# A change to a kernel

A Trainium2 kernel in Tile. Each change is traced through the code before it is run; then its result is given, and at the end why.

## The inputs

From the reference program:

~~~python
D_MODEL = 1024
BATCH = 1
SEQ = 512
DEPTH = 1
N_MEM = 256
NSA_WIDTH = D_MODEL // 2
HG_WIDTH = D_MODEL - NSA_WIDTH
NSA_HEAD_DIM = 64
NSA_HEADS = NSA_WIDTH // NSA_HEAD_DIM
NSA_KV_GROUPS = 2
NSA_HPG = NSA_HEADS // NSA_KV_GROUPS
CMP_BLOCK = 32
CMP_STRIDE = 16
CMP_HIDDEN = 256
SEL_BLOCK = 64
SEL_TOP_N = 16
WINDOW = 512
Q_BLOCK = 128
FORCE_BONUS = 1.0e4
HG_KEY_DIM = 128
HG_VAL_DIM = 128
HG_HEADS = HG_WIDTH // HG_VAL_DIM
HG_CHUNK = 64
XA_HEADS = 4
XA_HEAD_DIM = D_MODEL // XA_HEADS
MOE_GROUPS = 4
MOE_EXPERTS_PER_GROUP = 8
MOE_N_EXPERTS = MOE_GROUPS * MOE_EXPERTS_PER_GROUP
MOE_TOP_K = 2
MOE_D_FF = 512
MOE_BLOCK = 128
DEEPNORM_ALPHA = (2.0 * DEPTH) ** 0.25
DEEPNORM_BETA = (8.0 * DEPTH) ** -0.25
LN_EPS = 1e-5
RMS_EPS = 1e-6
NEG_INF = -1e30
NSA_Q_COLS = NSA_HEADS * NSA_HEAD_DIM
NSA_KV_COLS = NSA_KV_GROUPS * NSA_HEAD_DIM
NSA_GATE_COLS = NSA_HEADS * 3
HG_QF_COLS = HG_HEADS * HG_KEY_DIM
HG_IV_COLS = HG_HEADS * HG_VAL_DIM
~~~

The reference program's inputs, by name, type and shape:

~~~text
x: float32 [1, 512, 1024]
mem: float32 [1, 256, 1024]
w_in: float32 [1, 1024, 3352]
cmp_pe_k: float32 [1, 32, 64]
cmp_pe_v: float32 [1, 32, 64]
cmp_w1_k: float32 [1, 2048, 256]
cmp_w2_k: float32 [1, 256, 64]
cmp_w1_v: float32 [1, 2048, 256]
cmp_w2_v: float32 [1, 256, 64]
nsa_norm_g: float32 [1, 512]
hg_lb_logits: float32 [2, 512]
hg_norm_g: float32 [1, 128]
w_out: float32 [1, 1024, 1024]
ln1_g: float32 [1, 1024]
ln1_b: float32 [1, 1024]
xa_wq: float32 [1, 1024, 1024]
xa_wk: float32 [1, 1024, 1024]
xa_wv: float32 [1, 1024, 1024]
xa_wo: float32 [1, 1024, 1024]
ln2_g: float32 [1, 1024]
ln2_b: float32 [1, 1024]
moe_w_group: float32 [1, 1024, 4]
moe_b_group: float32 [1, 4]
moe_w_expert: float32 [1, 1024, 32]
moe_b_expert: float32 [1, 32]
moe_w_gate: float32 [1, 32, 1024, 512]
moe_w_up: float32 [1, 32, 1024, 512]
moe_w_down: float32 [1, 32, 512, 1024]
ln3_g: float32 [1, 1024]
ln3_b: float32 [1, 1024]
~~~

## The kernel

This version passes the check below. Parts that the changes do not touch are left out, as marked.

~~~python
from contextlib import ExitStack
from itertools import zip_longest
import numpy as np
import concourse.bacc as bacc
import concourse.bass as bass
import concourse.tile as tile
from concourse import mybir
from concourse.bass_utils import run_bass_kernel_spmd
F32 = mybir.dt.float32
F32R = mybir.dt.float32r
BF16 = mybir.dt.bfloat16
I32 = mybir.dt.int32
U8 = mybir.dt.uint8
AF = mybir.ActivationFunctionType
OP = mybir.AluOpType
AX = mybir.AxisListType
P = 128
S = 512
D = 1024
NT = S // P
KD = D // P
NEG = -1e30
ALPHA = 2.0 ** 0.25
LN_EPS = 1e-5
RMS_EPS = 1e-6
NE = 32
SLOTS = 2 * S
# ... lines 28 to 30 left out
NOWHERE = 65536.0
FITS = "a block starts below the number of token-expert pairs, 1024"
def body(ctx, tc, A, out):
    nc = tc.nc
    V, SC, PO, PE, SP = nc.vector, nc.scalar, nc.gpsimd, nc.tensor, nc.sync
    const = ctx.enter_context(tc.tile_pool(name="const", bufs=1))
# ... lines 37 to 40 left out
    soft = cA.enter_context(tc.tile_pool(name="soft", bufs=2))
    strm = cA.enter_context(tc.tile_pool(name="strm", bufs=3))
    one = cA.enter_context(tc.tile_pool(name="one", bufs=1))
# ... lines 44 to 46 left out
    def slot(tag, name, shape, dt=F32):
# ... lines 48 to 51 left out
    def bank(name, tag=None):
        if tag is None:
            tag = ("ps", "pj", "ps", "ph", "ps", "pj", "ps", "ph")[turn[0] % 8]
            turn[0] += 1
        return psum.tile([P, 512], F32, name=name, tag=tag, bufs=BANKS[tag])
    def f(ap):
        return ap.bitcast(F32)
    def mm(o, l, r, start, stop):
        PE.matmul(o, l, r, start=start, stop=stop, skip_group_check=True)
# ... lines 61 to 64 left out
    def parts(hi, lo, src, scale=None):
# ... lines 66 to 76 left out
    PO.iota(jmp, pattern=[[1, P]], base=0, channel_multiplier=-1, allow_small_or_imprecise_dtypes=True)
    ident = const.tile([P, P], F32, name="ident")
    V.tensor_scalar(ident, jmp, 0.0, None, op0=OP.is_equal)
    identb = cna.tile([P, P], BF16, name="identb")
    V.tensor_scalar(identb, jmp, 0.0, None, op0=OP.is_equal)
    maskb = cna.tile([P, P], BF16, name="maskb")
    V.tensor_scalar(maskb, jmp, 0.0, NEG, op0=OP.is_gt, op1=OP.mult)
    before = const.tile([P, P], BF16, name="before")
    V.tensor_scalar(before, jmp, 0.0, None, op0=OP.is_gt)
    ones = cna.tile([P, P], F32, name="ones")
    PO.memset(ones, 1.0)
    epsr = const.tile([P, 2], F32, name="epsr")
# ... lines 89 to 132 left out
        for _ in proj_parts(ws, rhs, outs):
# ... lines 134 to 143 left out
    def halves_of_banks(name, n, tag=None):
        bs = [bank(name, tag) for _ in range(n // 2)]
# ... lines 146 to 184 left out
    ps = bank("pssm")
# ... lines 186 to 222 left out
    w1 = []
    for jq, tg in enumerate(("r0", "r1", "r2", "x1")):
        w1.append(slot(tg, f"w1{jq}", [2, 4, 256]))
        for s, nm in enumerate(("k", "v")):
# ... lines 227 to 231 left out
    bs, os_ = halves_of_banks("psv", NT)
# ... lines 233 to 239 left out
    ps = bank("psg2")
# ... lines 241 to 244 left out
    SC.activation(G, G, AF.Exp, scale=-1.0)
    V.tensor_scalar(G, G, 1.0, None, op0=OP.add)
# ... lines 247 to 259 left out
    w2 = []
    for s, nm in enumerate(("k", "v")):
# ... lines 262 to 274 left out
    V.tensor_scalar(hu, hu, 0.044715, 1.0, op0=OP.mult, op1=OP.add)
    V.tensor_tensor(hu, hu, hid, OP.mult)
    V.tensor_scalar(hu, hu, -20.0, None, op0=OP.max)
    SC.activation(hu, hu, AF.Exp, scale=-2.0 * float(np.sqrt(2.0 / np.pi)))
    V.tensor_scalar(hu, hu, 1.0, None, op0=OP.add)
    V.reciprocal(hu, hu)
    V.tensor_tensor(hid, hid, hu, OP.mult)
    ps = bank("pshT", "ph")
    for c in range(2):
        PE.transpose(ps[:, c * P:(c + 1) * P], hid[:, c * P:(c + 1) * P], ident)
    hT = spare[:, 256:512].rearrange("p (c t) -> p c t", t=P)
# ... lines 286 to 289 left out
    ps = bank("pskc", "ph")
# ... lines 291 to 294 left out
    for hh in range(8):
# ... lines 296 to 301 left out
        ps = bank("psvc", "ph")
# ... lines 303 to 308 left out
    PO.iota(cval, pattern=[[P, NT], [-16, 32]], base=-31, channel_multiplier=1, allow_small_or_imprecise_dtypes=True)
    V.tensor_scalar(cval, cval, 0.0, None, op0=OP.is_ge)
# ... lines 311 to 315 left out
        ps = bank("psct", "ph")
# ... lines 317 to 320 left out
    for i in range(NT):
        ps = bank("psc2", "ph")
# ... lines 323 to 325 left out
        st = soft.tile([P, 3, 8], F32, name="sct")
# ... lines 327 to 337 left out
        ps = bank("psc3", "ph")
# ... lines 339 to 344 left out
    def nsa_pair(hp, fill=None):
# ... lines 346 to 348 left out
        for b in range(2):
            for r in range(2):
                h = 2 * hp + r
                Pt = soft.tile([P, 1280], F32, name="Pt")
                st = soft.tile([P, 3, 4], F32, name="st")
                for i in range(NT):
# ... lines 355 to 362 left out
                    SC.activation(Pt[:, offp[i]:offp[i] + n], ps[:, 0:n], AF.Exp, bias=st[:, 0, i:i + 1],
                                  accum_out=st[:, 1, i:i + 1])
# ... lines 365 to 368 left out
                for i in range(NT):
                    n = (i + 1) * P
                    V.tensor_scalar(Pt[:, offp[i]:offp[i] + n], Pt[:, offp[i]:offp[i] + n], st[:, 2, i:i + 1], None,
                                    op0=OP.mult)
                PT = soft.tile([P, 1280], F32, name="PT", bufs=3)
                for js in ((0,), (1, 3), (2,)):
                    ps = bank("pspt", "ps")
                    c = 0
                    for j in js:
                        for i in range(j, NT):
                            t = PE.transpose(ps[:, c:c + P], Pt[:, offp[i] + j * P:offp[i] + (j + 1) * P], ident)
                            if fill and i == 0:
                                tc.keep_in_program_order(t)
                            c += P
                    o0 = offt[js[0]]
                    (V.tensor_copy if js[0] == 1 else SC.copy)(PT[:, o0:o0 + c], ps[:, 0:c])
                PTs[r] = PT
                yield
            for j in range(NT):
                for r in range(2):
                    n = (NT - j) * P
                    mm(oT[r * 64:(r + 1) * 64, j * P:S], VN[:, j, b * P + g * 64:b * P + g * 64 + 64],
                       PTs[r][:, offt[j]:offt[j] + n], b == 0 and j == 0, False)
        mm(oT, VC[:, g, hp % 2, :], PcT[:, g, :], False, True)
        SC.copy(ON[:, hp, :], oT)
    Q0 = slot("x0", "Q0", [4, S])
    F_ = slot("r0", "F", [4, S])
    K_ = slot("r1", "K", [4, S])
    def hgrn_f():
        for c in range(2):
            pf = [bank("psf", "pj") for _ in range(2)]
            proj_T(ws, x_rhs, pf)
            hs = slice(2 * c, 2 * c + 2)
            for n in range(2):
                V.tensor_scalar(K_[:, 2 * c + n, :], pf[n], -43.0, None, op0=OP.max)
            SC.activation(K_[:, hs], K_[:, hs], AF.Exp, scale=-1.0)
            SC.activation(K_[:, hs], K_[:, hs], AF.Ln, bias=1.0)
            SC.activation(K_[:, hs], K_[:, hs], AF.Exp, scale=-1.0)
            for n in range(2):
# ... lines 408 to 410 left out
                V.tensor_scalar(K_[:, h], K_[:, h], lb[:, 1, h:h + 1], -1.0, op0=OP.subtract, op1=OP.mult)
    def hgrn_q():
        for c in range(2):
            pf = [bank("psq", "pj") for _ in range(2)]
            proj_T(ws, x_rhs, pf)
            for n in range(2):
                SC.copy(Q0[:, 2 * c + n], pf[n])
    HI = slot("r4", "HI", [NT, 512])
    def hgrn_i():
        for c in range(2):
            bs, os_ = halves_of_banks("psi", NT, "pj")
            proj_N(ws, x_lhs, os_)
            for n in range(2):
                SC.copy(HI[:, 2 * n:2 * n + 2, c * 256:(c + 1) * 256], bs[n].rearrange("p (i c) -> p i c", c=256))
    KL = K_
    OH = Q0
    def hgrn_head(h):
        ATT = cna.tile([P, 1280], F32, name="ATT", bufs=2)
        AD = ATT[:, 0:S].rearrange("p (a t) -> p a t", t=P)
        PO.memset(AD, 0.0)
        def level_out(n, lhs, rhs):
            ps = bank("psl", "ph")
            for a in range(4):
                ts = slice(a * P, (a + 1) * P)
                mm(ps[:, ts], lhs[:, ts], rhs[:, ts], a == 0, a == 3)
            V.copy_predicated(AD, lm[:, n, :].unsqueeze(1).to_broadcast([P, 4, P]),
# ... lines 437 to 440 left out
        for n in range(7):
# ... lines 442 to 447 left out
            V.tensor_tensor(q2[:, :, m:2 * m], q2[:, :, m:2 * m], c2[:, :, 0:1].to_broadcast([P, nb, m]), OP.mult)
            PO.tensor_tensor(k2[:, :, 0:m], k2[:, :, 0:m], c2[:, :, 1:2].to_broadcast([P, nb, m]), OP.mult)
# ... lines 450 to 452 left out
            yield
        QK = soft.tile([P, 3, P], F32, name="QK", tag="Pt")
        Qx, Kx = QK[:, 0:2], QK[:, 2]
        SC.copy(Qx[:, 0, :], qu[:, 2 * P:3 * P])
# ... lines 457 to 459 left out
        ps = bank("psx", "ph")
        mm(ps[:, 0:P], kl[:, 0:P], qu[:, P:2 * P], True, False)
        mm(ps[:, P:3 * P], Kx, qx, False, False)
        mm(ps[:, 3 * P:4 * P], kl[:, 2 * P:3 * P], qu[:, 3 * P:4 * P], False, True)
        ps2 = bank("psx2", "ph")
        mm(ps2[:, 0:2 * P], kl[:, P:2 * P], qx, True, True)
        SC.copy(ATT[:, 4 * P:8 * P], ps)
        SC.copy(ATT[:, 8 * P:10 * P], ps2[:, 0:2 * P])
        po = bank("pso", "ph")
        for j in range(NT):
            hi = HI[:, j, h * P:(h + 1) * P]
            mm(po[:, j * P:(j + 1) * P], hi, AD[:, j, :], j == 0, False)
            if j < 3:
                c = (4 * P, 8 * P, 7 * P)[j]
                mm(po[:, (j + 1) * P:S], hi, ATT[:, c:c + (3 - j) * P], False, j == 2)
        SC.copy(OH[:, h, :], po)
    QU = slot("r2", "QU", [4, S])
    def nsa(hp):
        for _ in nsa_pair(hp):
            pass
    def hgrn(*heads):
        for _ in zip_longest(*[hgrn_head(h) for h in heads]):
            pass
# ... lines 483 to 490 left out
    HG = slot("q0", "HG", [4, S])
    SG = slot("t3", "SG", [4, S])
    def gates():
        for c in range(2):
            pf = [bank("psgt", "pj") for _ in range(2)]
            yield from proj_parts(ws, x_rhs, pf)
# ... lines 497 to 499 left out
    for _ in range(EARLY):
        next(fill)
    hgrn(2, 3)
    def rms(rr, pr, n):
        SC.activation(rr, pr, AF.Ln, scale=1.0 / n, bias=epsr[:, 0:1])
        SC.activation(rr, rr, AF.Exp, scale=-0.5)
    SQ = slot("r1", "SQ", [4, S])
    RR = slot("r4", "RR", [4, S])
    for h in range(4):
        PO.tensor_tensor(SQ[:, h], OH[:, h], OH[:, h], OP.mult)
        pr = bank("psr2", "ph")
        mm(pr, ones, SQ[:, h], True, True)
        rms(RR[:, h], pr, 128)
        V.scalar_tensor_tensor(OH[:, h, :], OH[:, h, :], hgg, RR[:, h], op0=OP.mult, op1=OP.mult)
    HH, HL, NH = (slot(f"t{r}", f"mix{r}", [4, S], F32R) for r in range(3))
    NL = slot("q1", "NL", [4, S], F32R)
    def wcols(nm):
        return [[A[nm][0][:, c * 256:(c + 1) * 256]] for c in range(4)]
    def gated():
        for h in range(0, 4, 2):
            hs = slice(h, h + 2)
            V.tensor_scalar(SG[:, hs], HG[:, hs], -43.0, None, op0=OP.max)
            SC.activation(SG[:, hs], SG[:, hs], AF.Exp, scale=-1.0)
            SC.activation(SG[:, hs], SG[:, hs], AF.Ln, bias=1.0)
            SC.activation(SG[:, hs], SG[:, hs], AF.Exp, scale=-1.0)
            V.tensor_tensor(SG[:, hs], SG[:, hs], HG[:, hs], OP.mult)
            V.tensor_tensor(OH[:, hs], OH[:, hs], SG[:, hs], OP.mult)
            SC.copy(HH[:, hs], OH[:, hs])
            V.tensor_tensor(HL[:, hs], OH[:, hs], f(HH[:, hs]), OP.subtract)
    wo_ = stream(wcols("w_out"), halves=[(0, 1), (1, 1), (0, 0), (1, 0), (2, 1), (2, 0), (3, 1), (3, 0)])
    om = {}
    def out_half(c, hi, lo, first, ends=None):
        w = next(wo_)
        if first:
            om[c] = halves_of_banks("psm", NT, ("pj", "ph", None, None)[c])[1]
        for i, o in enumerate(om[c]):
            ts = slice(i * P, (i + 1) * P)
            for k in range(4):
                mm3(o, hi[:, k, ts], lo[:, k, ts], w[:, 0, k, :], w[:, 1, k, :], first and k == 0 and i % 2 == 0,
                    not first and k == 3)
            if ends:
                ends(i)
            yield
    def fills():
        n = 0
        for _ in fill:
            n += 1
            yield
        gated()
        for _ in ws:
            pass
        for c in range(2):
            yield from out_half(c, HH, HL, True)
    fl = fills()
    def steps():
        for n in FILLS:
            for _ in range(n):
                next(fl)
            yield
    for _ in nsa_pair(3, steps()):
        pass
    for _ in fl:
        pass
    pr = bank("psr", "ps")
    for c in range(4):
        sq = soft.tile([P, S], F32, name="sq", tag="PT", bufs=3)
        if c < 3:
            PO.tensor_tensor(sq, ON[:, c], ON[:, c], OP.mult)
        else:
            SC.activation(sq, ON[:, c], AF.Square)
        mm(pr, ones, sq, c == 0, c == 3)
    rr = soft.tile([P, S], F32, name="rr", tag="PT", bufs=3)
    rms(rr, pr, 512)
    for c in range(4):
        V.scalar_tensor_tensor(ON[:, c, :], ON[:, c, :], nsag[:, c:c + 1], rr, op0=OP.mult, op1=OP.mult)
        SC.copy(NH[:, c], ON[:, c])
        V.tensor_tensor(NL[:, c], ON[:, c], f(NH[:, c]), OP.subtract)
    def bcast_rows(t, names):
        for n, nm in enumerate(names):
            SP.dma_start(t[:, n, :], A[nm].to_broadcast([P, D]))
        return t
    stats = {}
    def statistics(xs, i, c, key, n):
        if (key, i) not in stats:
            stats[key, i] = lnp.tile([P, 4, 6], F32, name="bst")[:, 0:n, :]
        V.bn_stats(stats[key, i][:, c, :], xs)
    def residual(xs, ps, i, c, key):
        V.scalar_tensor_tensor(xs, xs, ALPHA, ps, op0=OP.mult, op1=OP.add)
        statistics(xs, i, c, key, 4)
    def moments(i, key):
        ag = lnp.tile([P, 4], F32, name="bag")
        mean, rs = ag[:, 0:1], ag[:, 2:3]
        V.bn_aggr(ag[:, 0:2], stats[key, i].rearrange("p a b -> p (a b)"))
        V.tensor_scalar(mean, mean, -1.0, None, op0=OP.mult)
        SC.activation(rs, ag[:, 1:2], AF.Ln, bias=epsr[:, 1:2])
        SC.activation(rs, rs, AF.Exp, scale=-0.5)
        return mean, rs, ag[:, 3:4]
    def normalise(xt, mean, rs, shift, gb, spare=False):
        if spare:
            V.tensor_tensor(shift, mean, rs, OP.mult)
            SC.activation(xt, xt, AF.Identity, scale=rs, bias=shift)
            PO.tensor_tensor(xt, xt, gb[:, 0, :], OP.mult)
            PO.tensor_tensor(xt, xt, gb[:, 1, :], OP.add)
        else:
            V.scalar_tensor_tensor(xt, xt, mean, gb[:, 0, :], op0=OP.add, op1=OP.mult)
            V.scalar_tensor_tensor(xt, xt, rs, gb[:, 1, :], op0=OP.mult, op1=OP.add)
    x1 = [slot(f"x{a}", f"x1{a}", [2, D]) for a in range(2)]
    for i in range(NT):
        SP.dma_start(x1[i // 2][:, i % 2, :], A["x"][0, i * P:(i + 1) * P, :])
    gb1 = bcast_rows(slot("r2", "gb1", [2, D]), ("ln1_g", "ln1_b"))
    def tok(x, i):
        return x[i // 2][:, i % 2, :]
    for c, half in ((0, 0), (1, 0), (2, 1), (2, 0), (3, 1), (3, 0)):
        cs = slice(c * 256, (c + 1) * 256)
        for _ in out_half(c, *((HH, HL, True) if half else (NH, NL, False)),
                          None if half else lambda i: residual(tok(x1, i)[:, cs], om[c][i], i, c, 1)):
            pass
    for _ in wo_:
        pass
    for i in range(NT):
        normalise(tok(x1, i), *moments(i, 1), gb1)
    mn = slot("r3", "mn", [2, D])
    for m in range(2):
        SP.dma_start(mn[:, m, :], A["mem"][0, m * P:(m + 1) * P, :])
    mT = [slot(f"r{4 + r}", f"mT{r}", [KD, 256], F32R) for r in range(2)]
    for m in range(2):
        for a in range(2):
            ps = bank("psmt")
            for k in range(4):
                PE.transpose(ps[:, k * P:(k + 1) * P], mn[:, m, (4 * a + k) * P:(4 * a + k + 1) * P], ident)
            ks, ts = slice(4 * a, 4 * a + 4), slice(m * P, (m + 1) * P)
            parts(mT[0][:, ks, ts], mT[1][:, ks, ts], ps.rearrange("p (k t) -> p k t", t=P))
    XV = [slot(f"r{r}", f"XV{r}", [2, D], F32R) for r in range(2)]
    ws = stream(wcols("xa_wv") + wcols("xa_wk") + wcols("xa_wq"))
    for c in range(4):
        bs, os_ = halves_of_banks("psxv", 2)
        proj_N(ws, lambda r, n, m: mT[r][:, n, m * P:(m + 1) * P], os_)
        cs = slice(c * 256, (c + 1) * 256)
        parts(XV[0][:, :, cs], XV[1][:, :, cs], bs[0].rearrange("p (m c) -> p m c", c=256))
    x1T = [[slot(f"t{2 * r + a}", f"x1T{r}{a}", [4, S], F32R) for a in range(2)] for r in range(2)]
    for i in range(NT):
        for a in range(2):
            ps = bank("pst")
            for k in range(4):
                PE.transpose(ps[:, k * P:(k + 1) * P], tok(x1, i)[:, (4 * a + k) * P:(4 * a + k + 1) * P], ident)
            ts = slice(i * P, (i + 1) * P)
            parts(x1T[0][a][:, :, ts], x1T[1][a][:, :, ts], ps.rearrange("p (k t) -> p k t", t=P))
    XK = [slot(f"k{r}", f"XK{r}", [KD, 256], F32R) for r in range(2)]
    for c in range(4):
        ps = [bank("psxk") for _ in range(2)]
# ... lines 650 to 653 left out
    for h in range(4):
        XQ = slot(f"q{h % 2}", "XQ", [2, 2, S], F32R)
        pq = [bank("psxq", "pj") for _ in range(2)]
# ... lines 657 to 660 left out
        st = soft.tile([P, 3, 4], F32, name="st")
        for i in range(NT):
            ps = bank("psxs", "ps")
            for kk in range(2):
                n = 2 * h + kk
                ts = slice(i * P, (i + 1) * P)
                mm3(ps[:, 0:256], XQ[:, 0, kk, ts], XQ[:, 1, kk, ts], XK[0][:, n, :], XK[1][:, n, :], kk == 0, kk == 1)
            V.tensor_reduce(st[:, 0, i:i + 1], ps[:, 0:256], AX.X, OP.max, negate=True)
            SC.activation(Px[:, i, :], ps[:, 0:256], AF.Exp, bias=st[:, 0, i:i + 1], accum_out=st[:, 1, i:i + 1])
        V.reciprocal(st[:, 2, :], st[:, 1, :])
        V.tensor_tensor(Px, Px, st[:, 2, :].unsqueeze(2).to_broadcast([P, NT, 256]), OP.mult)
        PXT = [soft.tile([P, 1280], F32R, name=f"PXT{r}", tag="PT", bufs=3)[:, 0:1024].rearrange("p (m t) -> p m t", t=S)
               for r in range(2)]
        for m in range(2):
            ps = bank("psxp", "ph")
            for i in range(NT):
                PE.transpose(ps[:, i * P:(i + 1) * P], Px[:, i, m * P:(m + 1) * P], ident)
            parts(PXT[0][:, m, :], PXT[1][:, m, :], ps)
        xo = slot(f"r{2 + h}", "XO", [2, 2, S], F32R)
        for kk in range(2):
            n = 2 * h + kk
            ps = bank("psxo", "ph")
            for m in range(2):
                cs = slice(n * P, (n + 1) * P)
                mm3(ps, XV[0][:, m, cs], XV[1][:, m, cs], PXT[0][:, m, :], PXT[1][:, m, :], m == 0, m == 1)
            parts(xo[:, 0, kk, :], xo[:, 1, kk, :], ps)
        XO.append(xo)
    for _ in ws:
        pass
    cR.close()
    wsrc = [(e, kind, hf) for e in range(NE) for kind in "gud" for hf in range(2)]
    W = {}
    ringA = ctx.enter_context(tc.tile_pool(name="ringA", bufs=1, side="right", reuse_waits="tile"))
    ring = [(ringA, n) for n in range(RING_A)]
    cT = ctx.enter_context(ExitStack())
    rt = cT.enter_context(tc.tile_pool(name="rt", bufs=1, side="right", reuse_waits="tile"))
    cL = ctx.enter_context(ExitStack())
    late = cL.enter_context(tc.tile_pool(name="late", bufs=1, side="right", reuse_waits="tile"))
    sent = [0]
    def next_place(shape, name):
        pool, place = ring[sent[0] % len(ring)]
        sent[0] += 1
        return pool.tile([P] + shape, F32, name=name, tag=f"w{place}")
    def pump(n=6):
        for e, kind, hf in wsrc[sent[0]:sent[0] + n]:
            t = next_place([2, D] if kind == "d" else [4, FF], f"w{kind}")
            if kind == "d":
                src = A["moe_w_down"][0, e, hf * 256:(hf + 1) * 256, :]
            else:
                src = A["moe_w_gate" if kind == "g" else "moe_w_up"][0, e, hf * 512:(hf + 1) * 512, :]
            SP.dma_start(t, src.rearrange("(p k) c -> p k c", p=P))
            W[e, kind, hf] = t
    def more(ctx, name, places):
        assert sent[0] == len(ring)
        pool = ctx.enter_context(tc.tile_pool(name=name, bufs=1, reuse_waits="tile"))
# ... lines 716 to 720 left out
    SP.dma_start(wr[:, :, 0:4], A["moe_w_group"][0].rearrange("(k p) c -> p k c", p=P))
    SP.dma_start(wr[:, :, 4:36], A["moe_w_expert"][0].rearrange("(k p) c -> p k c", p=P))
    SP.dma_start(br[:, 0:4], A["moe_b_group"].to_broadcast([P, 4]))
    SP.dma_start(br[:, 4:36], A["moe_b_expert"].to_broadcast([P, 32]))
    gbt = late.tile([P, 4, P], F32, name="gbt", tag="x2T", bufs=2)[0:16, 0, :]
    for n, nm in enumerate(("ln2_g", "ln2_b")):
        SP.dma_start(gbt[8 * n:8 * n + 8, :], A[nm].rearrange("o (k p) -> (o k) p", p=P))
    ps = bank("psgb", "ph")
    PE.transpose(ps[:, 0:16], gbt, ident[:16, :16])
    gcol, sums = scratch[:, 324:340], scratch[:, 340:412]
    V.tensor_copy(gcol, ps[:, 0:16])
    for n in (1, 0):
        t = wr if n == 0 else scratch[:, 412:700].rearrange("p (k c) -> p k c", c=36)
        V.tensor_tensor(t, wr, gcol[:, 8 * n:8 * n + 8].unsqueeze(2).to_broadcast([P, 8, 36]), OP.mult)
        V.tensor_reduce(sums[:, 36 * (1 - n):36 * (2 - n)], t.rearrange("p k c -> p c k"), AX.X, OP.add)
    ps = bank("pssum", "ph")
    mm(ps[:, 0:72], ones, sums, True, True)
# ... lines 738 to 740 left out
    PO.memset(onesb, 1.0)
    route = Router(nc, rt, scratch[:, 412:])
    gb2 = bcast_rows(slot("r0", "gb2", [2, D]), ("ln2_g", "ln2_b"))
    ws = stream(wcols("xa_wo"), place={7: "r1"})
# ... lines 745 to 747 left out
    for c in range(2):
        bs, os_ = halves_of_banks("psm", NT)
        cs = slice(c * 256, (c + 1) * 256)
        proj_N(ws, o_lhs, os_, lambda i: residual(tok(x2, i)[:, cs], os_[i], i, c, 2))
    w4 = [next(ws) for _ in range(4)]
    for _ in ws:
        pass
    pump(RING_A)
    x2d = ctx.enter_context(tc.tile_pool(name="x2d", bufs=1, space=bass.MemoryType.DRAM)).tile([S, D], F32, name="x2d")
    pslg = bank("pslg", "ph")
    def logits(i, a):
        xt = late.tile([P, 4, P], F32, name="x2T", bufs=2)
        ps = bank("psxt", "pj")
        for k in range(4):
            PE.transpose(ps[:, k * P:(k + 1) * P], tok(x2, i)[:, (4 * a + k) * P:(4 * a + k + 1) * P], ident)
        SC.copy(xt, ps.rearrange("p (k t) -> p k t", t=P))
        for k in range(4):
            mm(pslg[:, i * 36:i * 36 + 36], xt[:, k, :], wr[:, 4 * a + k, :], a == 0 and i == 0 and k == 0, a == 1 and k == 3)
    for i in range(NT):
        logits(i, 0)
    for i in range(NT):
        ps = bank("psm", "ps")
        for c in range(2):
            for k in range(KD):
                w = w4[2 * c + k // 4]
                mm3(ps[:, c * 256:(c + 1) * 256], o_lhs(0, k, i), o_lhs(1, k, i), w[:, 0, k % 4, :], w[:, 1, k % 4, :],
                    c == 0 and k == 0, c == 1 and k == KD - 1)
        for c in range(2):
            residual(tok(x2, i)[:, (2 + c) * 256:(3 + c) * 256], ps[:, c * 256:(c + 1) * 256], i, 2 + c, 2)
        logits(i, 1)
        mean, rs, shift = moments(i, 2)
        lg = route.lg[:, i, :]
        V.scalar_tensor_tensor(lg, sums[:, 36:72], mean, pslg[:, i * 36:i * 36 + 36], op0=OP.mult, op1=OP.add)
        V.scalar_tensor_tensor(lg, lg, rs, br, op0=OP.mult, op1=OP.add)
        if i % 2:
            route(i - 1, i + 1)
        normalise(tok(x2, i), mean, rs, shift, gb2, True)
        PO.dma_start(x2d[i * P:(i + 1) * P, :], tok(x2, i))
    cA.close()
    cL.close()
    moe(ctx, tc, A, out, x2, x2d, locals())
class Router:
    def __init__(self, nc, pool, scratch):
        self.nc = nc
        used = [0]
        def t(n, shape, dt=F32):
            return pool.tile([P] + shape, dt, name=n, bufs=1)
        def s(n):
            used[0] += n
            return scratch[:, used[0] - n:used[0]]
        self.io = s(32)
        nc.gpsimd.iota(self.io, pattern=[[1, 32]], base=0, channel_multiplier=0, allow_small_or_imprecise_dtypes=True)
        self.ion = {}
        for n in (4, 32):
            self.ion[n] = s(n)
            nc.vector.tensor_scalar(self.ion[n], self.io[:, 0:n], -float(n), None, op0=OP.add)
        self.ohg = s(4 * NT).rearrange("p (i n) -> p i n", n=4)
        self.em, self.tmp, self.b1, self.b2 = (s(32 * NT).rearrange("p (i n) -> p i n", n=32) for _ in range(4))
        self.idx = s(NT)
        self.lg = t("lg", [NT, 36])
        self.oh = t("oh", [2, NT, 32])
        self.asg, self.below = (t(n, [NT, 32], BF16) for n in ("asg", "below"))
        self.gm, self.m1, self.m2 = (t(n, [NT]) for n in ("gm", "m1", "m2"))
    def __call__(self, i0, i1):
        V, s, k = self.nc.vector, slice(i0, i1), i1 - i0
        def bc(ap, n):
            return ap[:, s].unsqueeze(2).to_broadcast([P, k, n])
        def row(ap, n):
            return ap.unsqueeze(1).to_broadcast([P, k, n])
        def first(vals, mx, n, oh, after=None):
            t = self.tmp[:, s, 0:n]
            V.tensor_tensor(t, vals, bc(mx, n), OP.is_equal)
            V.scalar_tensor_tensor(t, t, -float(n), row(self.io[:, 0:n], n), op0=OP.mult, op1=OP.add)
            V.tensor_reduce(self.idx[:, s], t, AX.X, OP.min)
            V.tensor_tensor(oh[:, s], row(self.ion[n], n), bc(self.idx, n), OP.is_equal)
            if after is not None:
                V.tensor_tensor(after, row(self.ion[n], n), bc(self.idx, n), OP.is_gt)
        gl, el, em = self.lg[:, s, 0:4], self.lg[:, s, 4:36], self.em[:, s]
        V.tensor_reduce(self.gm[:, s], gl, AX.X, OP.max)
        first(gl, self.gm, 4, self.ohg)
        V.tensor_scalar(self.ohg[:, s], self.ohg[:, s], -1.0, -NEG, op0=OP.add, op1=OP.mult)
        V.tensor_tensor(em.rearrange("p i (g e) -> p i g e", e=8), el.rearrange("p i (g e) -> p i g e", e=8),
                        self.ohg[:, s].unsqueeze(3).to_broadcast([P, k, 4, 8]), OP.add)
        V.tensor_reduce(self.m1[:, s], em, AX.X, OP.max)
        oh1, oh2 = self.oh[:, 0], self.oh[:, 1]
        first(em, self.m1, 32, oh1, self.b1[:, s])
        V.scalar_tensor_tensor(em, oh1[:, s], 3.0 * NEG, em, op0=OP.mult, op1=OP.add)
        V.tensor_reduce(self.m2[:, s], em, AX.X, OP.max)
        first(em, self.m2, 32, oh2, self.b2[:, s])
        V.tensor_tensor(self.asg[:, s], oh1[:, s], oh2[:, s], OP.add)
        V.tensor_tensor(self.below[:, s], self.b1[:, s], self.b2[:, s], OP.add)
def moe(ctx, tc, A, out, x2, x2d, env):
    nc = tc.nc
    V, SC, PO, PE, SP = nc.vector, nc.scalar, nc.gpsimd, nc.tensor, nc.sync
    bank, ident, before, onesb, f = (env[k] for k in ("bank", "ident", "before", "onesb", "f"))
    tok, mm, pump, W, route, epsr = (env[k] for k in ("tok", "mm", "pump", "W", "route", "epsr"))
    env["more"](ctx, "ringB", RING_B)
# ... lines 845 to 862 stand in the diff
    PO.memset(XG[:, :, SLOTS:SLOTS + P], 0.0)
    oh, asg = route.oh, route.asg
    psr = bank("psr", "ph")
    for i in range(NT):
        o = psr[:, i * 32:(i + 1) * 32]
        for j in range(i):
            mm(o, onesb, asg[:, j, :], False, False)
        mm(o, before, asg[:, i, :], i == 0, False)
        for j in range(NT):
            mm(o, onesb, route.below[:, j, :], False, False)
    for c, t in ((128, asg), (160, route.below)):
        for j in range(NT):
            mm(psr[:, c:c + 32], onesb, t[:, j, :], False, c == 160 and j == NT - 1)
    pos = gp.tile([P, 2, NT, 32], F32, name="pos")
    d = gp.tile([P, 2, NT], F32, name="d")
    V.tensor_tensor(pos, oh, psr[:, 0:128].rearrange("p (i e) -> p i e", e=32).unsqueeze(1).to_broadcast([P, 2, NT, 32]), OP.mult)
    V.tensor_reduce(d, pos, AX.X, OP.add)
    ge = gp.tile([P, 9, 2 * NT], F32, name="ge")
    V.tensor_tensor(ge, d.rearrange("p n i -> p (n i)").unsqueeze(1).to_broadcast([P, 9, 2 * NT]),
                    c128.unsqueeze(2).to_broadcast([P, 9, 2 * NT]), OP.is_ge)
    sl = gp.tile([P, 2 * NT], F32, name="sl")
    V.tensor_reduce(sl, ge[:, 1:9].rearrange("p c n -> p n c"), AX.X, OP.add)
    V.scalar_tensor_tensor(sl, sl, -128.0, d.rearrange("p n i -> p (n i)"), op0=OP.mult, op1=OP.add)
    V.tensor_tensor(ge[:, 0:8], ge[:, 0:8], ge[:, 1:9], OP.subtract)
    ohs = gp.tile([P, 2 * NT, P], BF16, name="ohs")
    tc_ = gp.tile([P, 2 * NT, 8, 2], BF16, name="tc")
    ps = bank("psid", "ph")
    for n in range(2):
        r = slice(n * NT, n * NT + NT)
# ... lines 892 to 898 stand in the diff
    V.tensor_copy(t2, ps[:, 0:16].rearrange("p (c h) -> p c h", h=2))
    V.tensor_tensor(idx, t2[:, :, 0], t2[:, :, 1], OP.add)
    xgs = []
    for c in range(8):
        xg = gp.tile([P, D], F32, name="xg", bufs=6)
        PO.indirect_dma_start(out=xg, out_offset=None, in_=x2d, in_offset=bass.IndirectOffsetOnAxis(ap=idx[:, c:c + 1], axis=0))
        xgs.append(xg)
    V.tensor_copy(cnt, psr[:, 128:192].rearrange("p (a e) -> p a e", e=32))
    V.tensor_copy(regs[:, 0, :], cnt[0:1, 1])
    V.tensor_copy(regs[:, 1, :], cnt[0:1, 0])
    for c, xg in enumerate(xgs):
        for a in range(2):
            ps = bank("psgt", ("ps", "pj")[a])
            for k in range(4):
                PE.transpose(ps[:, k * P:(k + 1) * P], xg[:, a * 512 + k:(a + 1) * 512:4], ident)
            (SC.copy if a else V.tensor_copy)(XG[:, 4 * a:4 * a + 4, c * P:(c + 1) * P],
                                              ps.rearrange("p (k t) -> p k t", t=P))
# ... lines 916 to 930 stand in the diff
    V.tensor_reduce(gs, gl, AX.X, OP.add)
# ... lines 932 to 953 stand in the diff
        else:
            ps = bank("psgu", "pj")
            gate, up = ps[:, 0:256], ps[:, 256:512]
            hs = hs[:, 0:256]
        for c, kind in enumerate("gu"):
            for k in range(KD):
                w = W[e, kind, k // 4][:, k % 4, :]
                if M == P:
                    mm(ps[kind], xe[:, k, :], w, k == 0, k == KD - 1)
                else:
                    for q in range(2):
                        mm(ps[q * 64:q * 64 + 64, c * 256:c * 256 + 256], xe[:, k, 0:64], w[:, q * 256:q * 256 + 256],
                           k == 0 and c == 0, k == KD - 1 and c == 1)
            if c == 0:
                SC.activation(hs, gate, AF.Silu)
                yield
        V.tensor_tensor(hs, hs, up, OP.mult)
        yield
        pt = bank("psht", "ph")
        n = 4 * M
        if M == P:
            for c in range(4):
                PE.transpose(pt[:, c * P:(c + 1) * P], hs[:, c // 2 * 256 + c % 2:(c // 2 + 1) * 256:2], ident)
        else:
# ... lines 978 to 1001 stand in the diff
        return nc.values_load(regs[0:1, n, e:e + 1], min_val=0, max_val=top, skip_runtime_bounds_check_because=FITS,
                              engines=engines)
    def gather(xe, off, M):
# ... lines 1005 to 1048 stand in the diff
            mine = n, off
            next(now)
            if last:
# ... lines 1052 to 1124 stand in the diff
        "ln3_g", "ln3_b"]
def build(nc, shapes):
    aps = {n: nc.dram_tensor(f"in_{n}_dram", shapes[n], F32, kind="ExternalInput").ap() for n in ARGS}
    o = nc.dram_tensor("out_0_dram", (1, S, D), F32, kind="ExternalOutput").ap()
    with tile.TileContext(nc) as tc, ExitStack() as ctx:
        pass
        body(ctx, tc, aps, o)
def kernel(**inputs):
    arrays = {n: np.ascontiguousarray(inputs[n]) for n in ARGS}
    nc = bacc.Bacc("TRN2", target_bir_lowering=False, num_devices=1)
    build(nc, {n: a.shape for n, a in arrays.items()})
    r = run_bass_kernel_spmd(nc, [{f"in_{n}_dram": a for n, a in arrays.items()}], core_ids=[0])
    return r.results[0]["out_0_dram"]
~~~

## The check

Each version is built for the chip and then run in the instruction-level simulator with its race detector on. The run must end, and the outputs must be finite and agree with the reference within bounds. A version can fail by a data race, a semaphore race, a deadlock, NaN or inf, wrong values, a read of memory that it has not written, or a refusal by the build. The simulator fills memory that was never written with NaN and refuses most reads of bytes that still belong to an earlier tile. Tile gives a tile its slot at its first write; tiles of one tag take their slots in the order in which the code first writes them, while other ready work may be reordered; a deadlock over slots is found when the kernel is built.

## Change 1, to the kernel above

~~~diff
--- before.py
+++ after.py
@@ -845,18 +845,24 @@
     mc = ctx.enter_context(tc.tile_pool(name="mc", bufs=1, reuse_waits="tile"))
     XG = mc.tile([P, KD, SLOTS + P], F32, name="XG")
     regs = mc.tile([1, 2, 32], I32, name="regs")
-    row = mc.tile([P, 2, NT], I32, name="row")
     cnt = mc.tile([P, 2, 32], F32, name="cnt")
-    to = mc.tile([64, NE], I32, name="to")
     base = mc.tile([P, 8], F32, name="base")
-    weight = mc.tile([P, 2, NT], F32, name="weight")
+    ios = mc.tile([P, P], F32, name="ios")
+    PO.iota(ios, pattern=[[1, P]], base=0, channel_multiplier=0, allow_small_or_imprecise_dtypes=True)
+    pair = mc.tile([P, 2 * NT, 32], F32, name="pair")
+    rank = mc.tile([P, 2 * NT], F32, name="rank")
+    vals = mc.tile([P, 3, 2 * NT], F32, name="vals")
+    eps3 = mc.tile([P, 1], F32, name="eps3")
+    PO.memset(eps3, LN_EPS / ALPHA ** 2)
     ms = ctx.enter_context(tc.tile_pool(name="ms", bufs=1, reuse_waits="tile"))
     cG = ExitStack()
     gp = cG.enter_context(tc.tile_pool(name="gp", bufs=1, reuse_waits="tile"))
     c128 = gp.tile([P, 9], F32, name="c128")
     PO.iota(c128, pattern=[[P, 9]], base=0, channel_multiplier=0, allow_small_or_imprecise_dtypes=True)
-    ios = gp.tile([P, P], BF16, name="ios")
-    PO.iota(ios, pattern=[[1, P]], base=0, channel_multiplier=0, allow_small_or_imprecise_dtypes=True)
+    iosb = gp.tile([P, P], BF16, name="iosb")
+    PO.iota(iosb, pattern=[[1, P]], base=0, channel_multiplier=0, allow_small_or_imprecise_dtypes=True)
+    c1 = gp.tile([P, P], F32, name="c1")[0:1]
+    PO.memset(c1, 1.0)
     tid = gp.tile([P, NT, 2], BF16, name="tid")
     PO.iota(tid[:, :, 0], pattern=[[0, NT]], base=0, channel_multiplier=1, allow_small_or_imprecise_dtypes=True)
     PO.iota(tid[:, :, 1], pattern=[[P, NT]], base=0, channel_multiplier=0, allow_small_or_imprecise_dtypes=True)
@@ -892,7 +898,7 @@
         V.tensor_tensor(tc_[:, r], ge[:, 0:8, r].rearrange("p c i -> p i c").unsqueeze(3).to_broadcast([P, NT, 8, 2]),
                         tid.unsqueeze(2).to_broadcast([P, NT, 8, 2]), OP.mult)
         for i in range(n * NT, n * NT + NT):
-            V.tensor_scalar(ohs[:, i], ios, sl[:, i:i + 1], None, op0=OP.is_equal)
+            V.tensor_scalar(ohs[:, i], iosb, sl[:, i:i + 1], None, op0=OP.is_equal)
             mm(ps[:, 0:16], ohs[:, i], tc_[:, i].rearrange("p c h -> p (c h)"), i == 0, i == 2 * NT - 1)
     idx = gp.tile([P, 8], I32, name="idx")
     t2 = gp.tile([P, 8, 2], F32, name="t2")
@@ -916,15 +922,10 @@
     bi = gp.tile([P, 8], I32, name="bi")
     PO.iota(bi, pattern=[[64, 8]], base=0, channel_multiplier=1)
     V.tensor_copy(base, bi)
-    tf = gp.tile([64, 2, NE], F32, name="tf")
-    V.tensor_scalar(tf[:, 0], cnt[0:64, 0], base[0:64, 0:1], NOWHERE, op0=OP.is_le, op1=OP.mult)
-    V.tensor_scalar(tf[:, 1], cnt[0:64, 1], base[0:64, 0:1], None, op0=OP.add)
-    V.tensor_tensor(to, tf[:, 0], tf[:, 1], OP.add)
-    V.tensor_copy(row, d)
     def bc(ap, n):
         return ap.unsqueeze(2).to_broadcast([P, NT, n])
     gs, gw, ex = (gp.tile([P, NT], F32, name=f"r{n}") for n in range(3))
-    w1, w2 = weight[:, 0], weight[:, 1]
+    w1, w2 = vals[:, 2, 0:NT], vals[:, 2, NT:2 * NT]
     gl = route.lg[:, :, 0:4]
     V.tensor_tensor(gl, gl, bc(route.gm, 4), OP.subtract)
     SC.activation(gl, gl, AF.Exp)
@@ -932,22 +933,88 @@
     V.reciprocal(gw, gs)
     V.tensor_tensor(ex, route.m2, route.m1, OP.subtract)
     SC.activation(ex, ex, AF.Exp)
-    V.tensor_scalar(w1, ex, 1.0, None, op0=OP.add)
+    V.tensor_scalar(w1, ex, 1.0, ALPHA, op0=OP.add, op1=OP.mult)
     V.reciprocal(w1, w1)
     V.tensor_tensor(w1, w1, gw, OP.mult)
     V.tensor_tensor(w2, w1, ex, OP.mult)
+    tf = gp.tile([P, NT], F32, name="tf")
+    PO.iota(tf, pattern=[[P, NT]], base=0, channel_multiplier=1, allow_small_or_imprecise_dtypes=True)
+    ohp = oh.rearrange("p n i e -> p (n i) e")
+    posp = pos.rearrange("p n i e -> p (n i) e")
+    V.tensor_tensor(posp, ohp, cnt[:, 1].unsqueeze(1).to_broadcast([P, 2 * NT, 32]), OP.mult)
+    V.tensor_reduce(rank, posp, AX.X, OP.add)
+    V.tensor_tensor(rank, d.rearrange("p n i -> p (n i)"), rank, OP.subtract)
+    V.tensor_copy(pair, ohp)
+    for n in range(2):
+        r = slice(n * NT, n * NT + NT)
+        V.tensor_copy(vals[:, 0, r], tf)
+        V.tensor_copy(vals[:, 1, r], d[:, 1 - n])
+    gb3 = []
+    for nm in ("ln3_g", "ln3_b"):
+        line = gp.tile([P, D], F32, name="line", tag="xg", bufs=6)[0:1]
+        SP.dma_start(line, A[nm])
+        for h in range(2):
+            t = bank("psgb", "ps")
+            mm(t, c1, line[:, h * 512:h * 512 + 512], True, True)
+            gb3.append(t)
     cG.close()
     env["cT"].close()
     env["more"](ctx, "ringC", RING_C)
     yd = ctx.enter_context(tc.tile_pool(name="yd", bufs=1, space=bass.MemoryType.DRAM)).tile([2 * S, D], F32, name="yd")
-    scattered = []
-    def scatter(Y, idx):
-        t = PO.indirect_dma_start(out=yd, out_offset=bass.IndirectOffsetOnAxis(ap=idx, axis=0), in_=Y, in_offset=None,
-                                  bounds_check=2 * S - 1, oob_is_err=False)
-        for o in scattered:
-            tc.declare_no_dep(t.ins, o, reason="rows of other slots")
-        scattered.append(t.ins)
-    def block(e, xe, hs, hT, Y, idx, M):
+    def table(e0, n, first):
+        own = base[:, first // 64:first // 64 + 1]
+        v = ms.tile([P, KD, P], F32, name="ox").rearrange("p k t -> p (k t)")[:, 0:24 * n].rearrange("p (j v e) -> p j v e", v=3, e=n)
+        for c in range(3):
+            V.tensor_tensor(v[:, :, c], pair[:, :, e0:e0 + n], vals[:, c].unsqueeze(2).to_broadcast([P, 2 * NT, n]), OP.mult)
+        ps = bank("pst", "ph")
+        for j in range(0, 2 * NT, 4):
+            o = ms.tile([P, 512], F32, name="oh")
+            V.tensor_scalar(sr[:, j:j + 4], rank[:, j:j + 4], -float(first), None, op0=OP.add)
+            for k in range(4):
+                V.tensor_scalar(o[:, k * P:(k + 1) * P], ios, sr[:, j + k:j + k + 1], None, op0=OP.is_equal)
+                mm(ps[:, 0:3 * n], o[:, k * P:(k + 1) * P], v[:, j + k].rearrange("p v e -> p (v e)"), j + k == 0,
+                   j + k == 2 * NT - 1)
+        t = ms.tile([P, 4, n], F32, name=f"t{n}")
+        w = ms.tile([P, n], F32, name=f"w{n}")
+        to = ms.tile([P, 3, n], I32, name=f"to{n}")
+        tok_, other, w_ = (ps[:, c * n:c * n + n] for c in range(3))
+        count, start = cnt[:, 0, e0:e0 + n], cnt[:, 1, e0:e0 + n]
+        none, early, place, no = (t[:, c] for c in range(4))
+        V.tensor_copy(w, w_)
+        V.tensor_scalar(none, count, own, None, op0=OP.is_le)
+        V.tensor_scalar(place, start, own, None, op0=OP.add)
+        V.tensor_tensor(early, other, place, OP.is_gt)
+        V.tensor_tensor(no, none, early, OP.is_ge)
+        V.scalar_tensor_tensor(to[:, 0], no, NOWHERE, place, op0=OP.mult, op1=OP.add)
+        V.tensor_tensor(no, none, early, OP.max)
+        V.scalar_tensor_tensor(to[:, 1], no, NOWHERE, tok_, op0=OP.mult, op1=OP.add)
+        V.scalar_tensor_tensor(to[:, 2], no, NOWHERE, other, op0=OP.mult, op1=OP.add)
+        return lambda e, M: (w[0:M, e - e0:e - e0 + 1], *(to[0:M, c, e - e0:e - e0 + 1] for c in range(3)))
+    def indirect(out, in_, to=None, of=None, top=S):
+        PO.indirect_dma_start(out=out, in_=in_, out_offset=to and bass.IndirectOffsetOnAxis(ap=to, axis=0),
+                              in_offset=of and bass.IndirectOffsetOnAxis(ap=of, axis=0), bounds_check=top - 1, oob_is_err=False)
+    def rows(at, M):
+        xr, Y = ms.tile([P, D], F32, name="xr"), ms.tile([P, D], F32, name="Y")
+        indirect(xr[0:M], x2d, of=at[2])
+        indirect(Y[0:M], yd, of=at[3], top=SLOTS)
+        return xr, Y, at
+    def complete(xr, at, M):
+        x = xr[0:M]
+        st = ms.tile([P, 16], F32, name="st")[0:M]
+        mean, var, rs = st[:, 12:13], st[:, 13:14], st[:, 14:15]
+        for h in range(2):
+            V.bn_stats(st[:, 6 * h:6 * h + 6], x[:, h * 512:h * 512 + 512])
+        V.bn_aggr(st[:, 12:14], st[:, 0:12])
+        SC.activation(rs, var, AF.Sqrt, bias=eps3[0:M])
+        for h in range(2):
+            xh = x[:, h * 512:h * 512 + 512]
+            V.scalar_tensor_tensor(xh, xh, mean, gb3[h][0:M], op0=OP.subtract, op1=OP.mult)
+        V.reciprocal(rs, rs)
+        for h in range(2):
+            xh = x[:, h * 512:h * 512 + 512]
+            V.scalar_tensor_tensor(xh, xh, rs, gb3[2 + h][0:M], op0=OP.mult, op1=OP.add)
+        indirect(out[0], x, to=at[2])
+    def block(e, xe, hs, hT, M):
         if M == P:
             ps = {"g": bank("psg", "pj"), "u": bank("psu", "pj")}
             gate, up = ps["g"], ps["u"]
@@ -978,24 +1045,29 @@
             for j in range(2):
                 PE.transpose(pt[:, j * P:(j + 1) * P], hs[:, j:256:2], ident)
         V.tensor_copy(hT[:, 0:n], pt[:, 0:n])
-        yield
+        xr, Y, at = yield
+        x, y = xr[0:M], Y[0:M]
+        w = at[0]
+        V.tensor_tensor(x, x, y, OP.add)
         if M == P:
             for h in range(2):
-                ps = bank("psy", "ps")
+                ps = bank("psy", "ph")
                 hh = slice(h * 512, h * 512 + 512)
                 for c in range(4):
                     mm(ps, hT[:, c * P:(c + 1) * P], W[e, "d", c // 2][:, c % 2, hh], c == 0, c == 3)
-                (V.tensor_copy if h else SC.copy)(Y[:, hh], ps)
+                SC.activation(y[:, hh], ps, AF.Copy, scale=w)
         else:
-            ps = bank("psy", "ps")
+            ps = bank("psy", "ph")
             for c in range(4):
                 o = c % 2 * P + c // 2 * 64
                 for q in range(2):
                     mm(ps[q * 64:q * 64 + 64, :], hT[:, o:o + 64], W[e, "d", c // 2][:, c % 2, q * 512:q * 512 + 512],
                        c == 0, c == 3)
             for q in range(2):
-                SC.copy(Y[0:64, q * 512:q * 512 + 512], ps[q * 64:q * 64 + 64, :])
-        scatter(Y[0:M, :], idx[0:M, :])
+                SC.activation(y[:, q * 512:q * 512 + 512], ps[q * 64:q * 64 + 64, :], AF.Copy, scale=w)
+        indirect(yd, y, to=at[1], top=SLOTS)
+        V.tensor_tensor(x, x, y, OP.add)
+        complete(xr, at, M)
         yield
     COMPUTE = [mybir.EngineType.PE, mybir.EngineType.DVE, mybir.EngineType.Activation, mybir.EngineType.Pool]
     def reg(n, e, top, engines):
@@ -1005,44 +1077,33 @@
         off = nc.s_assert_within(off, 0, SLOTS, skip_runtime_bounds_check_because=FITS)
         V.tensor_copy(xe[:, :, 0:M], XG[:, :, bass.ds(off, M)])
         return xe
-    def rows(e, b):
-        bs = ms.tile([P, 2], F32, name="bs")
-        first = base[:, 2 * b + 1:2 * b + 2]
-        V.tensor_tensor(bs[:, 1:2], cnt[:, 0, e:e + 1], first, OP.is_le)
-        V.tensor_tensor(bs[:, 0:1], cnt[:, 1, e:e + 1], first, OP.add)
-        idx = ms.tile([P, 1], I32, name="idx", bufs=4)
-        V.scalar_tensor_tensor(idx, bs[:, 1:2], NOWHERE, bs[:, 0:1], op0=OP.mult, op1=OP.add)
-        return idx
     def later_blocks(e, n, off, b=0, tiles=None):
         with tc.If(n > 64 + b * P):
-            tiles = tiles or (ms.tile([P, KD, P], F32, name="ox"), ms.tile([P, 512], F32, name="oh"),
-                              ms.tile([P, D], F32, name="oy"))
-            xe, hs, y = tiles
-            hT = xe[:, 0:4, :].rearrange("p k t -> p (k t)")
+            at = table(e, 1, 64 + b * P)
             def all_of(M):
-                for _ in block(e, gather(xe, off + (64 + b * P), M), hs, hT, y, rows(e, b), M):
-                    pass
+                xe = gather(ms.tile([P, KD, P], F32, name="ox"), off + (64 + b * P), M)
+                hT, hs = xe[:, 0:4, :].rearrange("p k t -> p (k t)"), ms.tile([P, 512], F32, name="oh")
+                now = block(e, xe, hs, hT, M)
+                for _ in range(3):
+                    next(now)
+                now.send(rows(at(e, M), M))
             if b == 0:
                 with tc.If(n > P) as many:
                     all_of(P)
-                    later_blocks(e, n, off, 1, tiles)
+                    later_blocks(e, n, off, 1)
                 with many.Else():
                     all_of(64)
             else:
                 all_of(P)
                 if b < 3:
-                    later_blocks(e, n, off, b + 1, tiles)
+                    later_blocks(e, n, off, b + 1)
     def numbers(e):
         return reg(0, e, SLOTS, [mybir.EngineType.DVE]), reg(1, e, S, COMPUTE)
-    ys = []
     def first_block(e, off):
-        if e % 2 == 0:
-            ys.append(ms.tile([P, D], F32, name="Y", bufs=2))
         hs, hT = (ms.tile([P, 256], F32, name=t) for t in ("hs", "hT"))
-        r = e % 2 * 64
-        return block(e, gather(ms.tile([P, KD, 64], F32, name="xe", bufs=2), off, 64), hs, hT, ys[-1][r:r + 64, :],
-                     to[:, e:e + 1], 64)
+        return block(e, gather(ms.tile([P, KD, 64], F32, name="xe"), off, 64), hs, hT, 64)
     with tc.manual_schedule(engines=set(COMPUTE)):
+        sr = ms.tile([P, 2 * NT], F32, name="sr")
         off, n = numbers(0)
         last, now = None, first_block(0, off)
         for e in range(NE):
@@ -1052,73 +1113,20 @@
                 next(last)
             if e < NE - 1:
                 off, n = numbers(e + 1)
+                next(now)
                 following = first_block(e + 1, off)
-            next(now)
+            if e == 0:
+                at = table(0, NE, 0)
             if last:
-                next(last)
+                last.send(lines)
                 pump(2)
             later_blocks(e, *mine)
             pump(4)
+            lines = rows(at(e, 64), 64)
             last, now = now, following
-    place = env["next_place"]
-    x3 = [place([2, D], "x3") for _ in range(2)]
-    gb3 = place([2, D], "gb3")
-    g3, b3 = gb3[:, 0, :], gb3[:, 1, :]
-    line = place([2, D], "line")[0:1]
-    one = place([P], "one")[0:1]
-    root = ms.tile([P, 1], F32, name="root")
-    for n, nm in enumerate(("ln3_g", "ln3_b")):
-        SP.dma_start(line[:, n, :], A[nm])
-    for i in range(NT - 1):
-        SP.dma_start(tok(x3, i), x2d[i * P:(i + 1) * P, :])
-    V.memset(one, 1.0)
-    def last_down():
-        for _ in last:
-            pass
-        behind = tc.keep_in_program_order
-        behind(PO.dma_start(tok(x3, NT - 1), x2d[(NT - 1) * P:NT * P, :]))
-        behind(SC.activation(root, epsr[:, 1:2], AF.Sqrt))
-        for n in range(2):
-            for h in range(2):
-                ps = bank("psgb3", "ps")
-                hh = slice(h * 512, h * 512 + 512)
-                behind(PE.matmul(ps, one, line[:, n, hh], start=True, stop=True))
-                behind(V.tensor_copy(gb3[:, n, hh], ps))
-        for i in range(NT):
-            behind(SC.activation(tok(x3, i), tok(x3, i), AF.Copy, scale=ALPHA))
-    last_down()
-    yg = [place([2, D], "yg") for _ in range(NT)]
-    for i in range(NT):
-        for n in range(2):
-            PO.indirect_dma_start(out=yg[i][:, n, :], out_offset=None, in_=yd,
-                                  in_offset=bass.IndirectOffsetOnAxis(ap=row[:, n, i:i + 1], axis=0))
-    for i in range(NT):
-        xt = tok(x3, i)
-        st = ms.tile([P, 4], F32, name="st", bufs=4)
-        mean, rs, shift = st[:, 0:1], st[:, 1:2], st[:, 2:3]
-        V.scalar_tensor_tensor(xt, yg[i][:, 0, :], weight[:, 0, i:i + 1], xt, op0=OP.mult, op1=OP.add)
-        V.scalar_tensor_tensor(xt, yg[i][:, 1, :], weight[:, 1, i:i + 1], xt, op0=OP.mult, op1=OP.add, accum_out=mean)
-        V.tensor_scalar(mean, mean, -1.0 / D, None, op0=OP.mult)
-        SC.activation(yg[i][:, 0, :], xt, AF.Square, bias=mean, accum_out=rs)
-        SC.activation(rs, rs, AF.Sqrt, scale=1.0 / D, bias=epsr[:, 1:2])
-        if i < 2:
-            V.reciprocal(rs, rs)
-            V.tensor_tensor(shift, mean, rs, OP.mult)
-            SC.activation(xt, xt, AF.Identity, scale=rs, bias=shift)
-            PO.tensor_tensor(xt, xt, g3, OP.mult)
-            if i == 0:
-                PO.tensor_tensor(xt, xt, b3, OP.add)
-                SP.dma_start(out[0, i * P:(i + 1) * P, :], xt)
-        else:
-            V.scalar_tensor_tensor(xt, xt, mean, g3, op0=OP.add, op1=OP.mult)
-            V.reciprocal(rs, rs)
-            for h in range(2):
-                hh = slice(h * 512, h * 512 + 512)
-                V.scalar_tensor_tensor(xt[:, hh], xt[:, hh], rs, b3[:, hh], op0=OP.mult, op1=OP.add)
-                SP.dma_start(out[0, i * P:(i + 1) * P, hh], xt[:, hh])
-    xt = tok(x3, 1)
-    tc.keep_in_program_order(V.tensor_tensor(xt, xt, b3, OP.add))
-    tc.keep_in_program_order(SC.dma_start(out[0, P:2 * P, :], xt))
+        next(last)
+        next(last)
+        last.send(lines)
 ARGS = ["x", "mem", "w_in", "cmp_pe_k", "cmp_pe_v", "cmp_w1_k", "cmp_w2_k", "cmp_w1_v", "cmp_w2_v", "nsa_norm_g",
         "hg_lb_logits", "hg_norm_g", "w_out", "ln1_g", "ln1_b", "xa_wq", "xa_wk", "xa_wv", "xa_wo", "ln2_g", "ln2_b",
         "moe_w_group", "moe_b_group", "moe_w_expert", "moe_b_expert", "moe_w_gate", "moe_w_up", "moe_w_down",
~~~

### Trace

1. The diff, hunk by hunk.
- Hunk 845: `row`, `to`, `weight` leave `mc`; `ios` (now F32), `pair`, `rank`, `vals`, `eps3` enter. `gp` gains `iosb` and `c1`.
- Hunk 892: the id one-hots compare with `iosb`.
- Hunk 916/932: `w1`, `w2` become slices of `vals`, divided by ALPHA. `tf`, `rank`, `pair`, `vals` are filled. `gb3` becomes four PSUM tiles of tag `ps`. New functions: `table`, `indirect`, `rows`, `complete`.
- Hunk 978: `block` receives `xr, Y, at` by `send`; `psy` moves to tag `ph`.
- Hunks 1005/1052: `later_blocks` and the main loop are reordered, `xe` has one buffer, and the whole final combine is removed.

2. Does each generator receive the right number of calls? `block` yields after the Silu, after the product, at `xr, Y, at = yield`, and at its end. Block 0 gets `next(now)` twice in trip e=0. In trip 1 it gets `next(last)` and then `last.send(lines)`. A middle block, 15, follows the same pattern in trips 15 and 16. Block 31 gets one `next(now)`, because the second stands under `if e < NE - 1`; after the loop come two `next(last)` and one `send`. `all_of` makes three `next` calls and a `send`. The counts agree.

3. Can a single `xe` slot jam? `following = first_block(e + 1, off)` writes xe(e+1) after `next(now)` has emitted the up matmuls, the last readers of xe(e). hs(e+1) is written by ACT before the transposes of hs(e) are emitted. Those transposes wait for the product of block e and for PE's preceding gate matmuls, and neither waits for the new Silu, so no cycle exists. xr and Y of e-1 are consumed by `send` before `later_blocks(e)` requests new ones.

4. PSUM. The untagged rotation names `ps` four times, `pj` twice and `ph` twice in eight; `BANKS` itself is in left-out lines. Four `gb3` tiles stay live for the rest of the kernel. After them no printed line requests `ps`: `psy`, `pst` and `psht` use `ph`, `psg`, `psu` and `psgu` use `pj`. That suits four banks. Only VectorE reads the `gb3` banks after their matmuls, and one PSUM input per instruction is what the Trainium skill's PSUM page permits.

5. Does the table hold the right numbers? `d` is the sorted slot and `cnt[:, 1]` is the expert's start, so `rank` is the row within the expert. The comparison with `ios` puts rank `first + p` on output partition p. `v` needs 24*32 = 768 of 1024 floats, and `pst` needs 96 columns. `base[:, first // 64]` gives columns 0, 1, 3, 5, 7 for first = 0, 64, 192, 320, 448, within 8. The returned tuple is weight, yd place, token, other place, matching at[0] to at[3].

6. Arithmetic of the result. Weights become gw/((1+ex)*ALPHA), and x2 is unscaled. Normalising x2 + sum/ALPHA with eps/ALPHA^2 equals the removed computation. `complete` forms (x-mean)*g, then *rs + b, with gb3[0:2] as g and gb3[2:4] as b. This agrees.

7. Is the partner row in yd before it is read? The partner has a smaller slot, hence a smaller expert. `rows(at(e, 64), 64)` follows `last.send(lines)` of e-1 and all later blocks up to e. `rows` in `later_blocks(e)` also follows that send. The removed `declare_no_dep` leaves the scatter and gather on `yd` to Tile's tracking, which orders them by completion semaphores. The same holds for repeated scatters to `out[0]`.

8. Space and legality. Old `ms`: xe 4096, Y 8192, ox 4096, oh 2048, oy 4096, hs+hT 2048 bytes, plus small tiles. New: xe 2048, Y 4096, xr 4096, ox 4096, oh 2048, hs+hT 2048, and roughly 1 KiB of tables. `ms` shrinks by about 5 KiB against growth of about 1.75 KiB in `mc` and `gp`. `SC.activation(..., AF.Copy, scale=w)` uses a [64, 1] scale, a form ScalarE takes. For q=1 the input starts at partition 64 and the scale at 0; the Trainium skill does not say that these must match.

9. Who writes `xr` and `Y` before `V.tensor_tensor(x, x, y, OP.add)`? Only `indirect(xr[0:M], x2d, of=at[2])` and `indirect(Y[0:M], yd, of=at[3], top=SLOTS)`, both with `oob_is_err=False`. The index is `no * NOWHERE + tok_`, with `no` the max of `none` and `early`. For `no` = 1 it is at least 65536, above 511 and 1023, so that row's transfer is dropped and its destination row is not written.

10. Expert 0, M = 64. Rows past its count have `none` = 1. Each occupied row has its partner in a higher expert, therefore in a higher slot, so `early` = 1. All 64 rows of both gathers are dropped. No memset of `xr` or `Y` stands anywhere in `rows`, `block` or before the loop. If expert 0 has more than 64 tokens, its later block meets the same condition even sooner, also entirely dropped.

11. Does masking close this? The final scatter to `out[0]` uses at[2], so junk never reaches the output, and `y` is overwritten before its scatter to `yd`. Values are safe, yet the add, both `bn_stats` and the normalisation still read those rows. In trip 1, `last.send(lines)` reads 64 unwritten rows of both tiles. Their bytes hold what whatever earlier tile held the space left there, or the NaN fill. In a middle trip, part of the rows are early or empty and keep the bytes of the previous `xr` tile, a different tile in the same slot.

12. Could the dropped gather count as a write of the whole destination? The printed lines do not show how the simulator assigns ownership for dropped rows. The passing version drops rows only in a scatter to DRAM and never in a gather, so it offers no cover. This is the main uncertainty.

13. Weighing. Order, banks, table contents and arithmetic close. The unwritten rows of `xr` and `Y` are met on every schedule, at the first completed block. The likely first failure is a refused read of bytes that no write gave to the tile; NaN on the way is the second possibility if those bytes were never used before. A pass requires the dropped gather to be treated as a write over finite old data.

Verdict before the run: it reads memory that it has not written, or goes out of bounds (chance of passing: 36 in 100).

### Result

The version deadlocked.

~~~text
DeadlockException: Deadlock detected!
Tile w1_5700 (needed by I-5673, BassTileConditionalBlock from kernel.py::1081) is waiting for a slot of tag 'w1' (without tag= or offset=, a tile's tag is its name) of pool 'ms' (bufs=1); all of that tag's slots are held by w1_5594.
If the tiles on a line above must be live at the same time, raise bufs= for their tag or give some of them another tag.
  line 1143, in kernel: build(nc, {n: a.shape for n, a in arrays.items()})
  line 1137, in build: with tile.TileContext(nc) as tc, ExitStack() as ctx:
~~~

## Trying a fix

The message says that the conditional at line 1081, `with tc.If(n > 64 + b * P):`, needs `w1_5700` while `w1_5594` holds the only slot. Tag `w1` comes from `name=f"w{n}"` in `table` at n = 1. For b = 0, `at = table(e, 1, 64 + b * P)` stands ahead of the inner If and Else, and both branches read it. `later_blocks(e, n, off, 1)`, nested in the If branch, first writes its own w1 before the Else branch's `all_of(64)` last reads the old one. Neither can move: the branches form one unit. `to1` is caught the same way. Each table must live and end within its branch. Building it in `all_of` supplies that for both tags without more SBUF.

~~~diff
--- before.py
+++ after.py
@@ -1080,6 +1080,6 @@
     def later_blocks(e, n, off, b=0, tiles=None):
         with tc.If(n > 64 + b * P):
-            at = table(e, 1, 64 + b * P)
             def all_of(M):
+                at = table(e, 1, 64 + b * P)
                 xe = gather(ms.tile([P, KD, P], F32, name="ox"), off + (64 + b * P), M)
                 hT, hs = xe[:, 0:4, :].rearrange("p k t -> p (k t)"), ms.tile([P, 512], F32, name="oh")
~~~

Each n = 1 table is now written and last read in one body before a deeper `later_blocks`, so `w1` and `to1` are free there; levels 1 to 3 already had that order. No space is added, though the b = 0 table is emitted in both branches. The main risk is the fault that this one may hide: rows of `xr` and `Y` whose gathers are dropped are read unwritten, as steps 9 to 12 describe. Those rows reach no output, which keeps the odds near even. Chance of passing: 52 in 100.

The patched version deadlocked.

~~~text
DeadlockException: Deadlock detected!
Tile psg_25333 (needed by I-25291, BassTileConditionalBlock from kernel.py::1081) is waiting for a slot of tag 'pj' of pool 'psum' (bufs=2); only 1 of that tag's slots is held (by psgu_25240), but this control-flow block can't start until as many are free as its body uses.
If the tiles on a line above must be live at the same time, raise bufs= for their tag or give some of them another tag.
  line 1143, in kernel: build(nc, {n: a.shape for n, a in arrays.items()})
  line 1137, in build: with tile.TileContext(nc) as tc, ExitStack() as ctx:
~~~

### A second try, on top of the first

The run shows the first fault gone: `w1` is no longer named, and another that it hid now shows. `psg_25333` of tag `pj` is needed inside the conditional at line 1081, whose body uses both of the two slots (`psg` and `psu`), while `psgu_25240` holds one. Blocks 0 to 30 get both `next(now)` calls before `later_blocks`, so their `psgu` is read out by the product. The second call stands under `if e < NE - 1`; block 31 stops after its gate half, with the up matmuls behind the conditional. A repair can run that second step in trip 31 and take one `next(last)` from the end, which keeps the count. Apart from this, steps 9 to 12 leave dropped rows of `xr` and `Y` unwritten but read; a memset in `rows` writes them.

~~~diff
--- before.py
+++ after.py
@@ -996,4 +996,6 @@
     def rows(at, M):
         xr, Y = ms.tile([P, D], F32, name="xr"), ms.tile([P, D], F32, name="Y")
+        PO.memset(xr[0:M], 0.0)
+        PO.memset(Y[0:M], 0.0)
         indirect(xr[0:M], x2d, of=at[2])
         indirect(Y[0:M], yd, of=at[3], top=SLOTS)
@@ -1116,4 +1118,6 @@
                 next(now)
                 following = first_block(e + 1, off)
+            else:
+                next(now)
             if e == 0:
                 at = table(0, NE, 0)
@@ -1125,5 +1129,4 @@
             lines = rows(at(e, 64), 64)
             last, now = now, following
-        next(last)
         next(last)
         last.send(lines)
~~~

Block 31 now reaches its product before `later_blocks(31)`, as the 31 blocks before it do, so both `pj` slots are free. After the loop one `next` and the `send` finish it. The memsets take no space and stand on the queue that issues the gathers; zero rows stay finite because eps3 is added to the variance. What remains is a fault that shows only once the kernel runs: a race over `yd` or `out`, or a wrong value. Chance of passing: 70 in 100.

The patched version passed the check.

The run confirms that both deadlocks are gone; the patched version was not run on a chip. The patch cures both deadlocks. At b = 0 the two branches of `later_blocks` no longer share one table, and block 31 now issues its up half before its conditional instead of after it. "Each table must live and end within its branch" is too strong: tiles allocated once and passed down, as `tiles` was before the change, would serve too. No run tested the two memsets alone, so their need is not proven, and they order each gather behind them.

## Why change 1 failed

With one slot per tag (code and message) and a conditional scheduled as a unit (Tile's behaviour), a tile written ahead of an `If` and read in its `Else` holds that slot through the whole `If`. In the second run the block at line 1081 also could not start until as many `pj` slots were free as its body uses (message). Before the change, `tiles` was allocated once and passed down, `rows` made its own small tiles, and `next(now)` ran unconditionally before `later_blocks`.

On a chip. The build stops while the instructions are being ordered, so no program exists and nothing reaches a chip.

The trace in hindsight. No step followed the nested `later_blocks(e, n, off, 1)`. Step 3 asked about slots only for `xe`, `hs`, `xr` and `Y`. Step 5 checked the contents of `w` and `to`, and step 8 their space, but neither checked their lifetimes.

Step 2's call counts are right, and it even noted that block 31 gets one `next(now)`. It did not ask what that block leaves open across `later_blocks`. Step 4 placed the tags in banks but did not count which of them stay held when a conditional starts. Step 13's statement that order and banks close is therefore false: the slots of `w1` and of `pj` both jam.

The first run refutes the likely failure of step 13: the build stopped before anything could be read. The dropped rows of steps 9 and 10 follow from the code. The patched version writes them first with memsets, so its pass does not tell whether the check would have refused them.

To carry over. When a change allocates tiles inside a recursive or nested conditional, list for each tag with few slots which outer tile is read anywhere inside the inner block, the `Else` branch included, or after it. Check this for small helper tiles and for PSUM banks as well as for the large tiles, and in the last trip of the loop as well as in a middle one.
